# A change to a kernel

A Trainium2 kernel in Tile. Each change is traced through the code before it is run; then its result is given, and at the end why.

## The inputs

From the reference program:

~~~python
D_MODEL = 1024
BATCH = 1
SEQ = 1024
DEPTH = 1
DEC_BATCH = 8
DEC_SEQ = 16
PAST_LEN = 512
CHUNK = 64
EPS = 1e-6
SSD_HEADS = 16
SSD_HEAD_DIM = 64
D_SSM = SSD_HEADS * SSD_HEAD_DIM
SSD_GROUPS = 2
D_STATE = 128
CONV_W = 4
D_CONV = D_SSM + 2 * SSD_GROUPS * D_STATE
FOX_HEADS = 8
FOX_HEAD_DIM = 64
D_FOX = FOX_HEADS * FOX_HEAD_DIM
Q_BLOCK = 128
D_MIX = D_SSM + D_FOX
SPLIT_SIZES = (D_SSM, D_CONV, SSD_HEADS, D_FOX, D_FOX, D_FOX, FOX_HEADS)
D_IN_PROJ = sum(SPLIT_SIZES)
D_FF = 4 * D_MODEL
kernel_name = "hybrid_ssd_fox_streaming_step"
_first_inputs = setup_inputs
_narrow_inputs = setup_inputs
~~~

The reference program's inputs, by name, type and shape:

~~~text
x_prompt: float32 [1, 1024, 1024]
x_sample: float32 [8, 16, 1024]
cache_k: float32 [1, 8, 512, 8, 64]
cache_v: float32 [1, 8, 512, 8, 64]
cache_logf: float32 [1, 8, 512, 8]
state_ssm: float32 [1, 8, 16, 64, 128]
state_conv: float32 [1, 8, 3, 1536]
norm1_w: float32 [1, 1024]
w_in: float32 [1, 1024, 4120]
conv_w: float32 [1, 4, 1536]
conv_b: float32 [1, 1536]
dt_bias: float32 [1, 16]
A_log: float32 [1, 16]
D_skip: float32 [1, 16]
ssd_norm_w: float32 [1, 1024]
f_bias: float32 [1, 8]
q_norm_w: float32 [1, 64]
k_norm_w: float32 [1, 64]
w_out: float32 [1, 1536, 1024]
norm2_w: float32 [1, 1024]
w_up: float32 [1, 1024, 4096]
w_down: float32 [1, 4096, 1024]
~~~

## The kernel

This version passes the check below. Parts that the changes do not touch are left out, as marked.

~~~python
from contextlib import ExitStack, contextmanager
import concourse.bass as bass
import concourse.tile as tile
from concourse import mybir
F32 = mybir.dt.float32
BF16 = mybir.dt.bfloat16
F32R = mybir.dt.float32r
I32 = mybir.dt.int32
AF = mybir.ActivationFunctionType
ALU = mybir.AluOpType
AX = mybir.AxisListType
PSUM = bass.MemoryType.PSUM
DRAM = bass.MemoryType.DRAM
P = 128
D_MODEL = 1024
SEQ = 1024
NB = 8
TS = 16
PAST = 512
T = SEQ + NB * TS
NT = T // P
NTP = SEQ // P
TB = 384
NTB = T // TB
KD = D_MODEL // P
HS = 16
HF = 8
DF = 4096
EPS = 1e-6
NEG = -1e30
NS = 2
MS = 5
NX = 5
MA = 2
MB = 0
FS = 6.0
M1 = 7
GS = 1
GB = 2
MY = 2
SB = 4
XB = 1
NF = DF // 256
TC = T // 4
NC = 2
ORDER = (1, 2, 5, 6, 7, 3, 4)
class Parts:
    def __init__(self, hi, lo):
        self.hi, self.lo = hi, lo
    def __getitem__(self, i):
        part, k = i
        return self.hi[:, k] if part == 0 else self.lo[k // 2][:, k % 2]
class Trunk:
    def __init__(self, nc, tc, I, O):
        self.nc, self.tc, self.I, self.O = nc, tc, I, O
        self.n = 0
    def pool(self, name, bufs=1, side="left", space=None):
        kw = dict(name=name, bufs=bufs, reuse_waits="tile")
        if space is not None:
            kw["space"] = space
        else:
            kw["side"] = side
        g = self.tc.tile_pool(**kw)
        return g
    def t(self, pool, shape, dt, tag, bufs=None):
        self.n += 1
        kw = {} if bufs is None else {"bufs": bufs}
        return pool.tile(shape, dt, tag=tag, name=f"{tag}_{self.n}", **kw)
    def psum(self, tag):
        if tag == "t" and self.turn:
            tag = self.turn[0]
            self.turn = self.turn[::-1]
        return self.t(self.pp[tag], [P, 512], F32, tag)
    @contextmanager
    def later(self, by=1000000):
        self.tc.cur_priority += by
        try:
            yield
        finally:
            self.tc.cur_priority -= by
    def rsqrt(self, pool, v, out, n):
# ... lines 82 to 89 left out
        for it in range(3):
            nc.vector.tensor_tensor(a, y, y, op=ALU.mult)
            nc.vector.tensor_tensor(a, a, xh, op=ALU.mult)
            nc.vector.scalar_tensor_tensor(out if it == 2 else y, a, 1.5, y, op0=ALU.add, op1=ALU.mult)
    def split(self, src, n, raw_pool, pool, tag, bufs, lo="v"):
        nc = self.nc
        raw = self.t(raw_pool, [P, n], F32, "wraw")
        nc.sync.dma_start(raw, src)
        w = self.t(pool, [P, 2, n], F32R, tag, bufs)
        nc.scalar.activation(w[:, 0, :], raw, AF.Copy)
        eng = nc.vector if lo == "v" else nc.gpsimd
        eng.tensor_tensor(w[:, 1, :], raw, w[:, 0, :].bitcast(F32), op=ALU.subtract)
        return w
    def mm(self, out, lhsT, rhs, start, stop):
        self.nc.tensor.matmul(out, lhsT, rhs, start=start, stop=stop)
    def consts(self):
        nc, I = self.nc, self.I
# ... lines 107 to 141 left out
    def params(self):
        nc, I, cp = self.nc, self.I, self.cp
        nc.sync.dma_start(self.bias24, I["bias24"].partition_broadcast(P))
        self.dsk = self.t(cp, [P, 8], F32, "dsk")
        nc.sync.dma_start(self.dsk, I["dsk"])
        self.snw = self.t(cp, [P, 8], F32, "snw")
        nc.sync.dma_start(self.snw, I["snw"])
        nc.vector.tensor_scalar(self.snw, self.snw, 0.5, None, op0=ALU.mult)
        self.w2 = self.t(self.cp0, [P, KD], F32, "w2")
        nc.sync.dma_start(self.w2, I["n2w"])
    def hi_tile(self, tb, dt):
        return self.t(self.xa if tb == 0 else self.xp, [P, KD, TB], dt, f"xh{tb}", 1)
    def lo_tile(self, tb, i, dt):
        return self.t(self.xa if tb == 0 else self.xp, [P, 2, TB], dt, f"xl{tb}{i}", 1)
    def load_x(self, tb, pr):
        nc, I = self.nc, self.I
# ... lines 158 to 197 left out
        nc, I, O, c = self.nc, self.I, self.O, self.c
# ... lines 199 to 298 left out
    def gates(self):
        nc, I, O, c = self.nc, self.I, self.O, self.c
        with self.pool("g1", 1) as p:
            N = NT * 24
# ... lines 303 to 326 left out
    def scans(self):
        nc, I, c = self.nc, self.I, self.c
        cp, dp = self.cp, self.dp
        with self.pool("sc1", 1) as p:
# ... lines 331 to 419 left out
            nc.sync.dma_start(self.nckTd, nT)
    def put_row(self, k, r, src):
        d = {"q1": self.QS, "k1": self.KS}.get(k)
        if d is None:
            d = self.rows[k][:, r, :, :]
        else:
            d = d[:, d.shape[1] - 4 + r, :].rearrange("h (i t) -> h i t", t=P)
        self.nc.sync.dma_start(d.rearrange("h i t -> i h t"), src)
    def product(self, ps, ws, xh):
        for k in range(KD):
            w = ws[k // 4]
            o = (k % 4) * P
            self.mm(ps[:, :TB], w[:, 0, o:o + P], xh[0, k], k == 0, False)
            self.mm(ps[:, :TB], w[:, 0, o:o + P], xh[1, k], False, False)
            self.mm(ps[:, :TB], w[:, 1, o:o + P], xh[0, k], False, k == KD - 1)
    def dense_in(self, order):
        nc, I, O, c = self.nc, self.I, self.O, self.c
        p = self.dtmp
        for cb in order:
# ... lines 439 to 475 left out
            yield 11.7
    def dense_z(self, tbs):
        nc, I = self.nc, self.I
        for cb in range(8):
# ... lines 480 to 491 left out
    def fox_operands(self, g, h, n, p, bufs, x="", big=None):
# ... lines 493 to 495 left out
        for w, src in (("k", self.KS[2 * g + h]), ("q", self.QS[2 * g + h])):
# ... lines 497 to 511 left out
    def fox_max(self):
# ... lines 513 to 523 left out
        for g in range(4):
            for h in range(2):
                r = self.fox_operands(g, h, 1, p, 1)
                for bank in (((0, 0), (2, 0)), ((1, 0), (5, 1)), ((3, 0),), ((4, 0),), ((4, 1), (6, 1)),
# ... lines 528 to 531 left out
                    for i, a in bank:
                        W = (i + 1) * P
# ... lines 534 to 573 left out
    def fox_prompt(self):
# ... lines 575 to 577 left out
        for g in range(4):
# ... lines 579 to 587 left out
            for h in range(2):
                if g == 2 and h == 1:
                    big = self.hi_tile(1, F32R).rearrange("p k t -> p (k t)")
                    big = [big[:, i * SEQ:(i + 1) * SEQ] for i in range(3)]
                    big.append(self.t(self.xp, [P, T], F32R, "r1b", 1)[:, 0:SEQ])
                    ops.append(self.fox_operands(g, h, 2, None, 1, "", big))
                else:
                    s = 1 - h if g == 3 else h
                    ops.append(self.fox_operands(g, h, 2, (self.fxr, self.fx2)[s], 1, str(s)))
            ol = []
            for a in range(2):
                ol.append(self.t(p, [P, 2, 512], F32, "ol", 2))
                for h in range(2):
                    nc.sync.dma_start(ol[a][64 * h:64 * h + 64, 1],
                                      self.lid[2 * g + h, 4 * a:4 * a + 4, :].rearrange("i t -> (i t)").partition_broadcast(64))
            for h in range(2):
                x, y = slice(64 * h, 64 * h + 64), slice(64 - 64 * h, 128 - 64 * h)
                r, v = ops[h], vs[h]
                for a in range(2):
                    o, li = ol[a][:, 0], ol[a][:, 1]
                    po = self.psum("mo"[a])
                    J = 4 * a + 4
                    for j in range(J):
# ... lines 611 to 624 left out
                        if n % 2 == 0:
                            nc.vector.tensor_copy(eh[:, 0, w], ps[:, w])
                        nc.vector.tensor_tensor(eh[:, 1, w], ps[:, w], eh[:, 0, w].bitcast(F32), op=ALU.subtract)
                        q = slice(lo - 512 * a, 512)
                        both = v[:, j].rearrange("p a d -> p (a d)")
# ... lines 630 to 634 left out
                    if h == 1:
                        nc.vector.tensor_tensor(o, o, li, op=ALU.mult)
                        st = self.t(p, [P, 2, 512], F32R, "st", 2)
                        nc.scalar.activation(st[:, 0, :], o, AF.Copy)
                        nc.vector.tensor_tensor(st[:, 1, :], o, st[:, 0, :].bitcast(F32), op=ALU.subtract)
                        if g == 3:
                            self.mo.append(st)
                            continue
                        for tb, t0, f0, n0 in ((0, 0, 0, 384), (1, 0, 384, 128)) if a == 0 else ((1, 128, 0, 256), (2, 0, 256, 256)):
                            nc.scalar.dma_start(self.mFd[g][tb][:, :, t0:t0 + n0], st[:, :, f0:f0 + n0].bitcast(F32))
    def fox_sample(self):
        nc, I, c = self.nc, self.I, self.c
        p = self.fsp
        if True:
# ... lines 649 to 682 left out
            for b in range(NB):
# ... lines 684 to 687 left out
                D = self.t(p, [P, PAST + P], F32, "D")
# ... lines 689 to 727 left out
            for g in range(4):
                st = self.t(p, [P, 2, P], F32R, "st", 2)
                nc.scalar.activation(st[:, 0], oS[:, g], AF.Copy)
                nc.vector.tensor_tensor(st[:, 1], oS[:, g], st[:, 0].bitcast(F32), op=ALU.subtract)
                nc.sync.dma_start(self.mFd[g][2][:, :, TB - P:TB], st.bitcast(F32))
            yield 0.1
    def ssd_load(self, g, ch, sx, nb):
        nc, p = self.nc, self.sp
        acsT = self.acsTd.rearrange("(c h) t -> c h t", h=HS)
        M = self.t(p, [P, 8, P], F32, "M", 3)
        nc.sync.dma_start(M, acsT[ch, 8 * g:8 * g + 8, :].partition_broadcast(P))
        bt = self.t(p, [P, P], F32, "bt", 2)
        nc.sync.dma_start(bt, self.bcD[g][ch])
        ct = self.t(self.sps if sx else p, [P, P], F32, "ct" + sx, nb)
        nc.sync.dma_start(ct, self.bcD[2 + g][ch])
        x = self.t(p, [P, 4, P], F32, "x", 2)
        nc.sync.dma_start(x, self.xD[g][ch].rearrange("b p t -> p b t"))
        return M, bt, ct, x
    def ssd_diag(self, g, ch, sx, nb, st=None):
# ... lines 747 to 749 left out
        E = None
        if smp:
            E = self.t(self.sps, [P, 4, P], F32, "E" + sx, nb)
# ... lines 753 to 755 left out
            nc.scalar.activation(E, E, AF.Exp)
        elif st is not None:
            ch_ = self.t(self.sp2, [P, 8, P], F32, "ch", 2)
            nc.scalar.activation(ch_, M, AF.Exp)
# ... lines 760 to 783 left out
        for j in range(4):
            for e in range(2):
                h = 2 * j + e
                out = pd[64 * e:64 * e + 64, j * P:(j + 1) * P]
                self.mm(out, xd[:, h, :], M[:, h, :], True, st is None)
                if st is not None:
                    self.mm(out, st[:, h * 64:(h + 1) * 64], ch_[:, h, :], False, True)
        y = self.t(self.sps if smp else p, [P, 4, P], F32, "y" + sx, 1 if smp else 2)
# ... lines 792 to 812 left out
    def ssd_sample(self):
        nc, I, O, c, p = self.nc, self.I, self.O, self.c, self.sps
        fl = lambda a: a.rearrange("p a b -> p (a b)")
        for g in range(2):
            y, ct, E, bk, xt = self.ssd_diag(g, NTP, "s", 1)
            D = self.t(self.dp, [NB, 4, TS, 640], F32, f"xbD{g}")
            for n, (src, w, o) in enumerate(((xt, 512, 0), (bk, P, 512))):
                for k, tag in enumerate(("my", "z")):
                    st = fl(self.t(self.mtp, [P, 4, P], F32, tag, 2))[:, 0:w]
                    if k == 0:
                        hi = st
                        nc.scalar.activation(hi.bitcast(F32R), src, AF.Copy)
                    else:
                        nc.gpsimd.tensor_tensor(st.bitcast(F32R), src, hi, op=ALU.subtract)
                    for q in ((k, k + 2), (2 * k, 2 * k + 1))[n]:
                        nc.scalar.dma_start(D[:, q, :, o:o + w], st)
            yield
            for q in range(2):
# ... lines 831 to 842 left out
                for i in range(4):
                    b = 4 * q + i
                    ts = slice(b * TS, (b + 1) * TS)
                    o4 = po.rearrange("p (j x) -> p j x", x=P)[:, :, 32 * i + TS * (i % 2):32 * i + TS * (i % 2) + TS]
                    nc.vector.tensor_tensor(E[:, :, ts], o4, E[:, :, ts], op=ALU.mult)
                ts = slice(q * 64, q * 64 + 64)
                nc.vector.tensor_tensor(y[:, :, ts], y[:, :, ts], E[:, :, ts], op=ALU.add)
                for i in range(4):
                    b = 4 * q + i
                    if b % 2 == 0:
                        S = self.t(p, [P, 640], F32R, "xb", XB)
# ... lines 854 to 881 left out
    def norm_ssd(self, tb, tag):
# ... lines 883 to 892 left out
        for g in range(2):
            rb = self.t(p, [P, TB], F32, f"rb{g}", 1)
            self.bcast_tok(p, rv[:, 3 * g:3 * g + 3], rb, tag, [self.t(p, [P, 4, P], F32R, x, 2)[:, 0:3] for x in ("z", "my")])
            for i in (2 * g, 2 * g + 1):
                ys = []
                for j in range(2):
                    k = 2 * i + j
                    ys.append(self.t(p, [P, 4, P], F32, "z", 2).rearrange("p a b -> p (a b)")[:, 0:TB])
                    nc.vector.scalar_tensor_tensor(ys[j], self.yz[i][:, j], self.snw[:, k:k + 1], rb, op0=ALU.mult, op1=ALU.mult)
                m.lo.append(self.lo_tile(tb, i, F32R))
                for j in range(2):
                    k = 2 * i + j
                    nc.scalar.activation(m[0, k], ys[j], AF.Copy)
                    nc.vector.tensor_tensor(m[1, k], ys[j], m[0, k].bitcast(F32), op=ALU.subtract)
    def out_ssd(self, tb):
        nc = self.nc
        mx = self.ms[tb]
        if tb == 1:
            self.x21, self.x22 = self.hi_tile(0, F32), [self.lo_tile(0, i, F32) for i in range(4)]
            x2 = Parts(self.x21, self.x22)
            self.x2 = [None] + [[x2[part, k] for k in range(KD)] for part in range(2)]
        for m in range(KD):
            xx = self.t(self.dz, [P, TB], F32, "zr", 2) if tb == 0 else self.x2[tb][m]
# ... lines 916 to 928 left out
    def out_fox(self):
# ... lines 930 to 932 left out
        for tb in range(NTB):
            tags = (("ka1", "kb1", "qa1"), ("qb1", "eh", "eh"), ("eh", "eh", "ol", "ol"))[tb]
            mf.append([])
            for k, tag in enumerate(tags):
                f = F32 if tag == "ol" else F32R
                m = self.t(self.fx2 if tag[1:] in ("a1", "b1") else self.fxp, [P, 2, 512], f, tag, {"eh": 4, "ol": 2}.get(tag, 1))
                m = m[:, :, 0:P if k == 3 else TB]
                src = self.mFd[k][tb][:, :, TB - P:TB] if k == 3 else self.mFd[k][tb]
                nc.sync.dma_start(m if tag == "ol" else m.bitcast(F32), src)
                mf[tb].append([(m.bitcast(F32R) if tag == "ol" else m, 0)])
        a, b = self.mo
        mf[0].append([(a[:, :, 0:TB], 0)])
        mf[1].append([(a[:, :, TB:512], 0), (b[:, :, 0:256], 128)])
        mf[2][3].insert(0, (b[:, :, 256:512], 0))
        mf[2][3][1] = (mf[2][3][1][0], 256)
        accs = [self.t(self.mtp, [P, TB], F32, f"rb{tb}", 1) for tb in range(2)]
        self.room = self.t(self.xap, [P, 2, 2 * TC], F32, "XA60")
        self.diag = self.t(self.xap, [P, 3, TB], F32R, "XA50")
        accs.append(self.room[:, 0, 0:TB])
        self.accs = accs
        for tbs in ((0, 1), (2,)):
            for m in range(KD):
                w = self.split(self.I["wof"][m], 512, self.wr, self.wp, "w", 4, "v")
                for tb in tbs:
                    xx, acc = self.x2[tb][m], accs[tb]
                    if tb == 0:
# ... lines 959 to 961 left out
                    for k in range(4):
                        o = k * P
                        for i, (x, t) in enumerate(mf[tb][k]):
                            out = ps[:, t:t + x.shape[2]]
                            self.mm(out, w[:, 0, o:o + P], x[:, 0, :], k == 0, False)
                            self.mm(out, w[:, 0, o:o + P], x[:, 1, :], False, False)
                            self.mm(out, w[:, 1, o:o + P], x[:, 0, :], False, k == 3 and i == len(mf[tb][k]) - 1)
                    with self.later(-1010000):
                        nc.vector.tensor_tensor(xx, ps[:, :TB], xx, op=ALU.add)
                        nc.gpsimd.dma_start(self.x2r[m][:, tb * TB:(tb + 1) * TB], xx)
                        if m == 0:
                            nc.scalar.activation(acc, xx, AF.Square)
                        else:
                            sq = self.t(self.mtp, [P, 4, P], F32, ("z", "my")[n % 2], 2).rearrange("p a b -> p (a b)")[:, 0:TB]
                            nc.scalar.activation(sq, xx, AF.Square)
                            nc.vector.tensor_tensor(acc, acc, sq, op=ALU.add)
            if tbs[0] == 0:
                with self.later(-1010000):
                    rb = self.norm2(tbs)
                self.XA = {i: self.block("A", i) for i in (1, 2, 3, 0)}
                with self.later(-1010000):
                    self.made_a = self.chain("A", ((0, (1, 2)), (1, (0, 3))), rb, self.XA)
                    self.rb = rb
    def norm2(self, tbs):
        nc = self.nc
        N = 3 * len(tbs)
        if N == 6:
            p, ps = self.mtp, self.psum("t")
        else:
            p, banks = self.x2p, self.bank2()
            ps = banks[:, 0]
        for n, tb in enumerate(tbs):
            for j in range(3):
                self.mm(ps[:, 3 * n + j:3 * n + j + 1], self.accs[tb][:, j * P:(j + 1) * P], self.c["ones"][:, 0:1], True, True)
        v = self.t(p, [P, 6], F32, "v", 1)[:, 0:N]
        rv = self.t(p, [P, 6], F32, "rv", 1)[:, 0:N]
        nc.vector.tensor_scalar(v, ps[:, 0:N], 1.0 / D_MODEL, EPS, op0=ALU.mult, op1=ALU.add)
        self.rsqrt(p, v, rv, N)
        rbs = []
        for n, tb in enumerate(tbs):
            if N == 6:
                rb = self.t(p, [P, TB], F32, f"rb{tb}", 1)
                self.bcast_tok(p, rv[:, 3 * n:3 * n + 3], rb, "om"[tb],
                               [self.t(p, [P, 4, P], F32R, x, 2)[:, 0:3] for x in ("z", "my")])
            else:
                rb = self.room[:, 1, 0:TB]
                self.bcast_tok(p, rv, rb, None, [self.diag[:, i].rearrange("p (a b) -> p a b", b=P) for i in range(2)], banks[:, 1])
            if N == 6:
                self.nc.scalar.activation(self.room[:, tb, TB:TB + TB - TC], rb[:, TC:TB], AF.Copy)
            rbs.append(rb)
        return rbs
    def chain(self, part, blocks, rbs, X):
        nc = self.nc
        pin = self.tc.keep_in_program_order
        lo = []
        for tb, ops in blocks:
            for p in range(KD // 2):
                src = self.pieces(part, p // 2, tb % 2)[p % 2]
                for k in (2 * p, 2 * p + 1):
                    x = self.x2[tb][k][:, 0:TC]
                    pin(nc.vector.scalar_tensor_tensor(x, x, self.w2[:, k:k + 1], rbs[tb][:, 0:TC], op0=ALU.mult, op1=ALU.mult))
                t = X[ops[p // 2]][p % 2]
                nc.scalar.activation(t[:, 0], src, AF.Copy)
                lo.append((t, src))
                if len(lo) > 1:
                    self.lo_part(*lo.pop(0))
        return self.lo_part(*lo.pop(0))
    def lo_part(self, t, src):
        return self.tc.keep_in_program_order(
            self.nc.vector.tensor_tensor(t[:, 1], src, t[:, 0].bitcast(F32), op=ALU.subtract))
    def scaled_rest(self, tb, rb):
        for k in range(KD):
            self.nc.vector.scalar_tensor_tensor(self.g3[:, k, (TB - TC) * tb:(TB - TC) * (tb + 1)], self.x2[tb][k][:, TC:TB],
                                                self.w2[:, k:k + 1], rb, op0=ALU.mult, op1=ALU.mult)
    def pieces(self, part, half, c):
        if (part, c) == ("B", 0):
            return [self.x22[2 * half + i][:, :, 0:TC] for i in range(2)]
        x = {("A", 0): self.x20, ("A", 1): self.x21, ("B", 1): self.g3}[part, c]
        return [x[:, 4 * half + 2 * i:4 * half + 2 * i + 2, 0:TC] for i in range(2)]
    def block(self, part, i):
        return [self.place(part, i, j, F32R) for j in range(2)]
    def place(self, part, i, j, dt):
        return self.t(self.xap if part == "A" else self.xbp, [P, 2, 2, TC], dt, f"X{part}{i or 4}{j}")
    def operand(self, part, i, X):
        nc = self.nc
        b11, b12 = self.pieces(part, 0, 0), self.pieces(part, 0, 1)
        b21, b22 = self.pieces(part, 1, 0), self.pieces(part, 1, 1)
        src, minus = {1: (b11, None), 2: (b21, None), 0: (b12, None), 3: (b22, None),
                      5: (b11, (b12, b11)), 6: (b11, (b22, b11)), 7: (b12, (b22, b12)), 4: (b21, (b21, b11))}[i]
        for j in range(2):
            if minus is not None:
                self.tc.keep_in_program_order(nc.vector.tensor_tensor(src[j], minus[0][j], minus[1][j], op=ALU.subtract))
            hi, lo = X[j][:, 0], X[j][:, 1]
            nc.scalar.activation(hi, src[j], AF.Copy)
            nc.vector.tensor_tensor(lo, src[j], hi.bitcast(F32), op=ALU.subtract)
    def bank2(self):
        return self.t(self.pd, [P, 2, 512], F32, "D", 4)
    def raws(self, load, n, raw=None, plain=False):
        a = {}
        for ij, pool, tag in ((0, self.wr, "wraw"), (1, self.wr, "wraw"), (2, self.wr, "wraw"), (3, self.wr, "wraw") if plain else (3, self.wr2, "a22")):
            a[ij] = raw[ij] if raw is not None and ij < 3 else self.t(pool, [P, 512], F32, tag)[:, 0:n]
            nc = self.nc
            nc.sync.dma_start(a[ij], load(ij))
        return a[0], a[1], a[2], a[3]
    def parts(self, src, n, w=None):
        nc = self.nc
        if w is None:
            w = self.t(self.wp, [P, 2, 512], F32R, "w", 4)
        nc.scalar.activation(w[:, 0, 0:n], src, AF.Copy)
        nc.vector.tensor_tensor(w[:, 1, 0:n], src, w[:, 0, 0:n].bitcast(F32), op=ALU.subtract)
        return w
    def weights(self, load, n, raw=None, pin=lambda x: x):
        a11, a12, a21, a22 = self.raws(load, n, raw)
        v = self.nc.vector
        yield 1, self.parts(a11, n)
        yield 2, self.parts(a12, n)
        s1 = self.t(self.wr2, [P, 512], F32, "s1", 1)[:, 0:n]
        pin(v.tensor_tensor(s1, a21, a22, op=ALU.add))
        yield 5, self.parts(s1, n)
        s2 = self.t(self.wr2, [P, 512], F32, "s2", 1)[:, 0:n]
        v.tensor_tensor(s2, s1, a11, op=ALU.subtract)
        yield 6, self.parts(s2, n)
        pin(v.tensor_tensor(a21, a11, a21, op=ALU.subtract))
        yield 7, self.parts(a21, n)
        v.tensor_tensor(a12, a12, s2, op=ALU.subtract)
        yield 3, self.parts(a12, n)
        yield 4, self.parts(a22, n)
    def strassen(self, load, nk, rhs, ev, after=None, raw=None, pre=None, **kw):
        for i, w in self.weights(load, nk * P, raw, **kw):
            if i == 1 and pre is not None:
                pre()
            ps = self.bank2()
            for part in range(2):
                for k in range(nk):
                    hi, lo = rhs(i, part, k)
                    o = slice(k * P, (k + 1) * P)
                    out = ps[:, part, 0:TC]
                    self.mm(out, w[:, 0, o], hi, k == 0, False)
                    self.mm(out, w[:, 0, o], lo, False, False)
                    self.mm(out, w[:, 1, o], hi, False, k == nk - 1)
            ev(i, ps[:, :, 0:TC])
            if after is not None:
                after(i)
    def squared(self, h):
        nc = self.nc
        nc.scalar.activation(h, h, AF.Relu)
        nc.scalar.activation(h, h, AF.Square)
    def hidden_out(self, f, hb, ts, n):
        nc = self.nc
        def put(slot, x):
            go = lambda: nc.gpsimd.dma_start(self.Hd[f][:, slot], x)
            self.late.append(go) if f == NF - 1 else go()
        sub = lambda o, a, b: nc.vector.tensor_tensor(o, a, b, op=ALU.subtract)
        H = lambda b: hb[b]
        if n == 0:
            put(0, H(0))
        elif n == 3:
            put(2, H(3))
        elif n == 1:
            sub(ts[0], H(1), H(0))
            put(3, ts[0])
            sub(ts[1], H(3), ts[0])
            put(4, ts[1])
            sub(ts[2], H(3), H(1))
            put(5, ts[2])
        else:
            put(1, H(2))
            sub(ts[3], H(2), ts[1])
            put(6, ts[3])
    def up_plain(self, f, A, B):
        nc, I = self.nc, self.I
        halves = lambda part, i, dt: [self.place(part, i, j, dt) for j in range(2)]
        hb = [x[:, j] for x in halves("B", (6, 7)[f], F32) for j in range(2)]
        if f:
            ws = [x.rearrange("p a b t -> p (a b t)")[:, 0:1024].rearrange("p (a b) -> p a b", a=2)
                  for x in [self.place("A", i, 1, F32R) for i in (5, 6)] + halves("A", 7, F32R)]
        else:
            ws = [None] * 4
        a = [self.parts(x, 512, w) for x, w in zip(self.raws(lambda ij: I["wu"][f, ij], 512, plain=True), ws)]
        for part, X in enumerate((A, B)):
            if f:
                groups = (((0, 0), (0, 1)), ((1, 0), (1, 1)))
            else:
                groups = (((0, 0), (1, 0)), ((0, 1), (1, 1)))
            for group in groups:
                banks = self.bank2()
                order = [(n, half, j) for half in range(2) for j in range(2) for n in range(2)]
                if f:
                    order.sort()
                for n, half, j in order:
                    row, col = group[n]
                    ps = banks[:, n, 0:TC]
                    w, x = a[2 * row + half], X[((1, 2), (0, 3))[col][half]][j]
                    for k in range(2):
                        o = slice((2 * j + k) * P, (2 * j + k + 1) * P)
                        self.mm(ps, w[:, 0, o], x[:, 0, k], half == j == k == 0, False)
                        self.mm(ps, w[:, 0, o], x[:, 1, k], False, False)
                        self.mm(ps, w[:, 1, o], x[:, 0, k], False, half == j == k == 1)
                    if half == j == 1:
                        h = hb[2 * row + col][:, part]
                        nc.scalar.activation(h, ps, AF.Relu)
                        nc.scalar.activation(h, h, AF.Square)
            yield
        ts = [x[:, j] for x in halves("B", 5, F32) for j in range(2)]
        for n in (0, 3, 1, 2):
            self.hidden_out(f, hb, ts, n)
        yield
    def up(self, f):
        nc, I = self.nc, self.I
        if f % 2 == 0:
            hb = self.t(self.x2p, [P, 4, 2, TB], F32, "x20")[:, :, :, 0:TC]
        else:
            hb = self.t(self.xa, [P, 4, 2, TB], F32, "xh0", 1)[:, :, :, 0:TC]
        ts = [self.lo_tile(0, j, F32)[:, :, 0:TC] for j in range(4)]
        add = lambda o, a, b: nc.vector.tensor_tensor(o, a, b, op=ALU.add)
        h = [hb[:, b] for b in range(4)]
        def done(n):
            self.squared(h[n])
            self.hidden_out(f, h, ts, n)
        def ev(i, ps):
            if i == 1:
                nc.scalar.activation(h[0], ps, AF.Copy)
                nc.scalar.activation(h[1], ps, AF.Copy)
            elif i == 2:
                add(h[0], ps, h[0])
                done(0)
            elif i == 5:
                nc.scalar.activation(h[3], ps, AF.Copy)
# ... lines 1190 to 1193 left out
                add(h[1], h[1], h[3])
                add(h[3], h[3], h[2])
                done(3)
            elif i == 3:
                add(h[1], ps, h[1])
                done(1)
            else:
                add(h[2], ps, h[2])
                done(2)
        def rhs(i, part, k):
            x = (self.XA, self.XB)[part][i][k // 2]
            return x[:, 0, k % 2], x[:, 1, k % 2]
        self.strassen(lambda ij: I["wu"][f, ij], 4, rhs, ev)
    def mlp(self):
        XA, XB = self.XA, {}
        self.XB = XB
        self.late = []
        for i in (1, 2, 0, 3):
            XB[i] = self.block("B", i)
        first, second = (self.up_plain(f, XA, XB) for f in range(2))
        next(first)
        next(second)
        with self.later(-1010000):
            rb, = self.norm2((2,))
            made_b = self.chain("B", ((2, (1, 2)),), {2: rb}, XB)
        for ins, tbs in ((self.made_a, (0, 1)), (made_b, (2,))):
            with self.tc.issue_after(ins.ins):
                for tb in tbs:
                    self.scaled_rest(tb, self.room[:, tb, TB:TB + TB - TC] if tb < 2 else rb[:, TC:TB])
        for i in (0, 3):
            self.operand("B", i, XB[i])
        next(first)
        next(first)
        next(second)
        for i in (5, 6, 4, 7):
            XA[i] = self.block("A", i)
            self.operand("A", i, XA[i])
        next(second)
        for i in (5, 6, 7, 4):
            XB[i] = self.block("B", i)
            self.operand("B", i, XB[i])
        for f in range(NC, NF):
            self.up(f)
    def hidden(self, f, i):
        n = ORDER.index(i)
        n = 2 * n + f % 4 if f % 4 < 2 else 7 * (f % 4) + n
        h = self.hs[f, i] = self.place("AB"[n // 2 % 2], ORDER[n // 4], n % 2, F32R)
        self.nc.gpsimd.dma_start(h[:, 1].bitcast(F32), self.Hd[f][:, (1, 2, 3, 5, 6, 7, 4).index(i)])
    def hidden_parts(self, f, i):
        nc = self.nc
        self.parted.add((f, i))
        h = self.hs[f, i]
        raw = h[:, 1].bitcast(F32)
        nc.scalar.activation(h[:, 0], raw, AF.Copy)
        nc.vector.tensor_tensor(h[:, 1], raw, h[:, 0].bitcast(F32), op=ALU.subtract)
    def yrows(self, q, x):
        y = self.y[q]
        for r in range(2):
            v = x(2 * q + r).rearrange("p (b t) -> p b t", t=TB)
            for c, d, o in ((0, v[:, 0, 0:TC], y[r][0][:, 0]), (0, v[:, 2, 0:TC], y[r][0][:, 1]),
                            (1, v[:, 1, 0:TC], y[r][1][:, 0]),
                            (1, v[:, :, TC:TB], y[r][1][:, 1].rearrange("p (b t) -> p b t", t=TB - TC))):
                yield r, c, d, o
    def load_y(self, q, eng):
        for r, c, d, o in self.yrows(q, lambda m: self.x2r[m]):
            eng.dma_start(o, d)
    def down(self, q, fs, first, last, after, **kw):
        nc, O = self.nc, self.O
        if first and q == 3:
            self.a2[q] = self.t(self.al, [P, 2, TC], F32, "a23")
        y, a2 = self.y[q], self.a2[q]
        raw = None
        if first and q == 0:
            r = self.t(self.al, [P, 2, TC], F32, "a23").rearrange("p a t -> p (a t)")
            raw = [self.t(self.al, [P, 256], F32, "a11"), r[:, 0:256], r[:, 256:512]]
        add = lambda o, a: nc.vector.tensor_tensor(o, a, o, op=ALU.add)
        def both(rc, a):
            if q in self.yw:
                o = self.yw[q]
                add(o[:, :, 1] if rc == "r" else o[:, 1], a.unsqueeze(1).to_broadcast([P, 2, 2, TC]))
            else:
                for j in range(2):
                    add(y[j][1] if rc == "r" else y[1][j], a)
        def out(r0, c0):
            if last:
                for r, c, d, o in self.yrows(q, lambda m: O["yT"][m * P:(m + 1) * P, :]):
                    if (r, c) == (r0, c0):
                        nc.sync.dma_start(d, o)
        def ev(i, ps):
            if i == 1:
                add(y[0][0], ps)
                if first:
                    nc.scalar.activation(a2, ps, AF.Copy)
                else:
                    add(a2, ps)
            elif i == 2:
                add(y[0][0], ps)
                out(0, 0)
            elif i == 5:
                both("r", ps)
            elif i == 6:
                add(a2, ps)
                if last:
                    add(y[0][1], a2)
                    both("c", a2)
            elif i == 7:
                both("c", ps)
                out(1, 1)
            elif i == 3:
                add(y[0][1], ps)
                out(0, 1)
            else:
                add(y[1][0], ps)
                out(1, 0)
        def rhs(i, part, k):
            h = self.hs[fs[k], i]
            assert (fs[k], i) in self.parted, (q, fs, fs[k], i)
            return h[:, 0, part], h[:, 1, part]
        ks = slice(fs[0] * P, (fs[-1] + 1) * P)
        self.strassen(lambda ij: self.I["wd"][q, ij, :, ks], len(fs), rhs, ev, after, raw, **kw)
    def mlp_down(self):
        self.hs = {}
        steps = [(0, 0, 1), (1, 0, 2), (2, 0, 3), (3, 0, 3), (0, 2, 4), (1, 3, 5), (2, 4, 6), (3, 4, 7), (0, 5, 8), (1, 6, 9),
                 (2, 7, 10), (3, 8, 11), (0, 9, 12), (1, 10, 12), (2, 11, 13), (3, 12, 15), (0, 13, 15), (2, 14, 15), (1, 13, 15)]
        end = {f: n for n, (q, a, b) in enumerate(steps) for f in range(a, b + 1)}
        nc = self.nc
        parts = [self.t(self.x2p, [P, KD, TC], F32, "g3")] + [self.t(p, [P, KD * TB], F32, n) for p, n in ((self.x2p, "x20"), (self.xa, "xh0"))]
        parts[1:] = [p.rearrange("p (a t) -> p a t", t=TC)[:, 0:KD + 2] for p in (x[:, 0:(KD + 2) * TC] for x in parts[1:])]
        self.yw = {q: p[:, 0:KD].rearrange("p (r c t) n -> p r c t n", r=2, c=2) for q, p in enumerate(parts)}
        self.y = {q: [[y[:, r, c] for c in range(2)] for r in range(2)] for q, y in self.yw.items()}
        lo = [self.lo_tile(0, j, F32)[:, :, 0:TC] for j in range(4)]
        self.y[3] = [lo[0:2], lo[2:4]]
        self.a2 = {q: self.t(self.al, [P, 2, TC], F32, f"a2{q}") for q in (0,)}
        for q in (1, 2):
            self.a2[q] = parts[q][:, KD:KD + 2]
        self.load_y(0, nc.sync)
        for i in ORDER:
            for f in range(2):
                self.hidden(f, i)
        for put in self.late:
            put()
        for i in ORDER:
            self.hidden(2, i)
        for i in ORDER:
            self.hidden(3, i)
        self.load_y(2, nc.gpsimd)
        self.load_y(3, nc.gpsimd)
        begin = {f: min(n for n, (q, a, b) in enumerate(steps) if a <= f <= b) for f in range(NF)}
        coming = [(f, i) for f in (2, 3) for i in ORDER]
        self.parted = set()
        for i in ORDER:
            for f in range(2):
                self.hidden_parts(f, i)
        wait = []
        for n, (q, a, b) in enumerate(steps):
            def after(i):
                wait.append([])
                for f in range(NF - 4):
                    if end[f] == n:
                        self.hidden(f + 4, i)
                        wait[-1].append((f + 4, i))
                if len(wait) > 4:
                    coming.extend(wait.pop(0))
                coming.sort(key=lambda fi: (begin[fi[0]], ORDER.index(fi[1])))
                for _ in range(2 if len(coming) > 3 else 1):
                    if coming:
                        self.hidden_parts(*coming.pop(0))
            kw = {}
            if n in (1, 2):
                kw["pin"] = self.tc.keep_in_program_order
            if n == 1:
                kw["pre"] = lambda: self.load_y(1, nc.sync)
            self.down(q, list(range(a, b + 1)), n < 4, b == NF - 1, after, **kw)
    def beside(self, a, b, n):
        for _ in a:
            for _ in range(n):
                next(b, None)
            yield
    def weave(self, dense, chain):
        for _ in chain:
            pass
        with self.later():
            for _ in dense:
                pass
    def build(self):
        nc, tc, I, O = self.nc, self.tc, self.I, self.O
        from itertools import chain
        with ExitStack() as es:
            self.cp0 = es.enter_context(self.pool("const0"))
            c1 = ExitStack()
            self.cp = cp = c1.enter_context(self.pool("const1", 1))
            self.dp = dp = es.enter_context(self.tc.tile_pool(name="dram", bufs=1, space=DRAM))
            sb, s3, s12 = ExitStack(), ExitStack(), ExitStack()
            pb = sb.enter_context(self.pool("psb", 2, space=PSUM))
            pt = s3.enter_context(self.pool("pst", 1, space=PSUM))
            self.turn = "tc"
            pc = s12.enter_context(self.pool("psc", 2, space=PSUM))
            self.pp = {"d": pb, "t": pt, "c": pt, "s": pc, "o": pc}
            ld = lambda pl, nm, shape, src: (lambda t: (nc.sync.dma_start(t, src), t)[1])(self.t(pl, shape, F32, nm))
            self.rstd1 = self.t(cp, [P, NT], F32, "rstd1")
            self.dt = self.t(cp, [P, NT, HS], F32, "dt")
# ... lines 1395 to 1406 left out
            self.mFd = [[self.t(dp, [P, 2, TB], F32, f"mFd{g}{tb}") for tb in range(NTB)] for g in range(4)]
            ws, xas, xs = ExitStack(), ExitStack(), ExitStack()
            self.wp = ws.enter_context(self.pool("w", 4, "right"))
            self.wr = ws.enter_context(self.pool("wr", 3, "right"))
            self.xa = xas.enter_context(self.pool("xa", 1, "right"))
            self.xp = xs.enter_context(self.pool("xh", 1, "right"))
            self.r1b = self.t(self.xp, [P, T], F32, "r1b")
            self.cF = self.t(cp, [P, NTP, HF], F32, "cF")
            self.nlc = self.t(cp, [P, NTP, HF], F32, "nlc")
            self.qkTd = self.t(dp, [P, 2, 4, P], F32, "qkTd")
            sc = ExitStack()
            self.c2 = sc.enter_context(self.pool("c2", 1))
            self.lf = self.t(self.c2, [P, NT, HF], F32, "lf")
            self.acs = self.t(self.c2, [P, NT, HS], F32, "acs")
# ... lines 1421 to 1426 left out
            self.turn = ""
            pc = s3.enter_context(self.pool("ps1", 1, space=PSUM))
            self.pp = {"d": pb, "t": pt, "u": pc, "s": pc, "o": pc, "c": pt, "m": pc}
            p3, sps, p4, fx_, fm, fr_ = (ExitStack() for _ in range(6))
            self.dz = p4.enter_context(self.pool("dz", 1, "right"))
            mt = ExitStack()
            self.mtp = mt.enter_context(self.pool("mt", 1))
            self.fmp = fm.enter_context(self.pool("fm", 1, "right"))
            fx = self.fox_max()
            with self.pool("dx", 1, "right") as self.dtmp, self.pool("fs", 2) as self.fsp:
                self.cwh = ld(self.dtmp, "cwh", [P, 12, 4], I["cw"])
                self.cbh = ld(self.dtmp, "cbh", [P, 12], I["cb"])
# ... lines 1439 to 1446 left out
                nc.gpsimd.dma_start(O["sconv_o"], self.scv)
            self.sp = p3.enter_context(self.pool("ssd", 2))
            self.sp2 = p3.enter_context(self.pool("ssc", 2))
            self.sps = sps.enter_context(self.pool("sps", 2))
            self.mtags = "um"
            with self.later():
                self.dense_z((0,))
                self.dense_z((1, 2))
# ... lines 1455 to 1457 left out
            for ch in range(NTP):
                for g in range(2):
                    self.ssd(g, ch, st[g])
                    for _ in range(NS):
                        next(smp, None)
                    if ch == MS and g == 1:
                        for _ in smp:
                            pass
                        sps.close()
                        self.fxs = fr_.enter_context(self.pool("fxs", 1, "right"))
                    for _ in range(NX):
                        next(fx, None)
                if ch == MA:
                    for _ in fx:
                        pass
                    fm.close()
                    self.fxr = fr_.enter_context(self.pool("fxr", 1, "right"))
                if MB <= ch < MB + 3:
                    self.mix_ssd(next(mixes))
                    if ch == MB + 2:
                        self.norm_ssd(0, "m")
            p3.close()
            self.fxp = fx_.enter_context(self.pool("fx", 2))
            self.fx2 = fx_.enter_context(self.pool("fx2", 1))
            fp = self.fox_prompt()
            def some_fox(step):
                while step > 0:
                    u = next(fp, None)
                    if u is None:
                        break
                    step -= u
# ... lines 1489 to 1494 left out
            for _ in fp:
                pass
            with self.later():
                for tb in range(NTB):
                    self.out_ssd(tb)
            fr_.close()
            p4.close()
            xs.close()
            self.x2p = xas.enter_context(self.pool("x2", 1, "right"))
            self.x20 = self.t(self.x2p, [P, KD, TB], F32, "x20")
            self.x2[0] = [self.x20[:, k] for k in range(KD)]
            self.g3 = self.t(self.x2p, [P, KD, TC], F32, "g3")
            xo, xb = ExitStack(), ExitStack()
            self.xap = xo.enter_context(self.pool("XA", 1, "right"))
            with self.later():
                self.out_fox()
            fx_.close()
# ... lines 1512 to 1514 left out
            sb.close()
            self.pd = es.enter_context(self.pool("psD", 4, space=PSUM))
            self.wr2 = es.enter_context(self.pool("wr2", 2))
            self.al = es.enter_context(self.pool("AL", 1))
            self.xbp = xb.enter_context(self.pool("XB", 1))
            with self.later():
                self.mlp()
            with self.later():
                self.mlp_down()
            xb.close()
# ... lines 1525 to 1527 left out
def layout(inp):
    import numpy as np
    g = {k: np.asarray(v) for k, v in inp.items()}
    a = {}
# ... lines 1532 to 1534 left out
    oz, oc, od, oq, ok, ov, of = 0, 1024, 2560, 2576, 3088, 3600, 4112
    gs = []
    for i in range(4):
# ... lines 1538 to 1540 left out
        m = np.concatenate(cols, 1)
        gs.append(m.reshape(KD, P, -1).transpose(1, 0, 2).reshape(P, -1))
    a["wq0"] = gs[0]
    a["wq"] = np.stack(gs[1:])
# ... lines 1545 to 1566 left out
OUTS = {"yT": (D_MODEL, T), "kx": (NT, P, 512), "vx": (NT, P, 512), "lf": (P, NT, HF), "pssm": (P, 1024),
        "sssm": (NB, P, 1024), "pconv": (P, 12, 3), "sconv_o": (P, 12, NB, 3)}
def kernel(**inputs):
    import numpy as np
    import concourse.bacc as _bacc
    from concourse.bass_utils import run_bass_kernel_spmd as _run
    nc = _bacc.Bacc("TRN2", target_bir_lowering=False, num_devices=1)
    arrays = layout(inputs)
    I = {k: nc.dram_tensor("in_" + k, v.shape, mybir.dt.from_np(v.dtype), kind="ExternalInput").ap()
         for k, v in arrays.items()}
    O = {k: nc.dram_tensor("out_" + k, s, F32, kind="ExternalOutput").ap() for k, s in OUTS.items()}
    with tile.TileContext(nc, schedule_with_timeline_sim=True) as tc:
        Trunk(nc, tc, I, O).build()
    res = _run(nc, [{"in_" + k: v for k, v in arrays.items()}], core_ids=[0]).results[0]
# ... lines 1581 to 1596 left out
~~~

## The check

Each version is built for the chip and then run in the instruction-level simulator with its race detector on. The run must end, and the outputs must be finite and agree with the reference within bounds. A version can fail by a data race, a semaphore race, a deadlock, NaN or inf, wrong values, a read of memory that it has not written, or a refusal by the build. The simulator fills memory that was never written with NaN and refuses most reads of bytes that still belong to an earlier tile. Tile gives a tile its slot at its first write; tiles of one tag take their slots in the order in which the code first writes them, while other ready work may be reordered; a deadlock over slots is found when the kernel is built.

## Change 1, to the kernel above

~~~diff
--- before.py
+++ after.py
@@ -1041,6 +1041,8 @@
     def block(self, part, i):
         return [self.place(part, i, j, F32R) for j in range(2)]
     def place(self, part, i, j, dt):
+        if part == "A" and i in (5, 6):
+            i, j = 5 + j, i - 5
         return self.t(self.xap if part == "A" else self.xbp, [P, 2, 2, TC], dt, f"X{part}{i or 4}{j}")
     def operand(self, part, i, X):
         nc = self.nc
@@ -1050,7 +1052,8 @@
                       5: (b11, (b12, b11)), 6: (b11, (b22, b11)), 7: (b12, (b22, b12)), 4: (b21, (b21, b11))}[i]
         for j in range(2):
             if minus is not None:
-                self.tc.keep_in_program_order(nc.vector.tensor_tensor(src[j], minus[0][j], minus[1][j], op=ALU.subtract))
+                with self.tc.issue_after(self.made_b.ins):
+                    nc.vector.tensor_tensor(src[j], minus[0][j], minus[1][j], op=ALU.subtract)
             hi, lo = X[j][:, 0], X[j][:, 1]
             nc.scalar.activation(hi, src[j], AF.Copy)
             nc.vector.tensor_tensor(lo, src[j], hi.bitcast(F32), op=ALU.subtract)
@@ -1070,18 +1073,21 @@
         nc.scalar.activation(w[:, 0, 0:n], src, AF.Copy)
         nc.vector.tensor_tensor(w[:, 1, 0:n], src, w[:, 0, 0:n].bitcast(F32), op=ALU.subtract)
         return w
-    def weights(self, load, n, raw=None, pin=lambda x: x):
+    def weights(self, load, n, raw=None, behind=None):
         a11, a12, a21, a22 = self.raws(load, n, raw)
         v = self.nc.vector
         yield 1, self.parts(a11, n)
         yield 2, self.parts(a12, n)
         s1 = self.t(self.wr2, [P, 512], F32, "s1", 1)[:, 0:n]
-        pin(v.tensor_tensor(s1, a21, a22, op=ALU.add))
+        with ExitStack() as es:
+            if behind is not None:
+                es.enter_context(self.tc.issue_after(behind))
+            v.tensor_tensor(s1, a21, a22, op=ALU.add)
         yield 5, self.parts(s1, n)
         s2 = self.t(self.wr2, [P, 512], F32, "s2", 1)[:, 0:n]
         v.tensor_tensor(s2, s1, a11, op=ALU.subtract)
         yield 6, self.parts(s2, n)
-        pin(v.tensor_tensor(a21, a11, a21, op=ALU.subtract))
+        v.tensor_tensor(a21, a11, a21, op=ALU.subtract)
         yield 7, self.parts(a21, n)
         v.tensor_tensor(a12, a12, s2, op=ALU.subtract)
         yield 3, self.parts(a12, n)
@@ -1162,7 +1168,7 @@
                         nc.scalar.activation(h, ps, AF.Relu)
                         nc.scalar.activation(h, h, AF.Square)
             yield
-        ts = [x[:, j] for x in halves("B", 5, F32) for j in range(2)]
+        ts = [x[:, j] for x in halves("B", 5 + f, F32) for j in range(2)]
         for n in (0, 3, 1, 2):
             self.hidden_out(f, hb, ts, n)
         yield
@@ -1215,8 +1221,8 @@
         next(second)
         with self.later(-1010000):
             rb, = self.norm2((2,))
-            made_b = self.chain("B", ((2, (1, 2)),), {2: rb}, XB)
-        for ins, tbs in ((self.made_a, (0, 1)), (made_b, (2,))):
+            self.made_b = self.chain("B", ((2, (1, 2)),), {2: rb}, XB)
+        for ins, tbs in ((self.made_a, (0, 1)), (self.made_b, (2,))):
             with self.tc.issue_after(ins.ins):
                 for tb in tbs:
                     self.scaled_rest(tb, self.room[:, tb, TB:TB + TB - TC] if tb < 2 else rb[:, TC:TB])
@@ -1245,7 +1251,7 @@
         h = self.hs[f, i]
         raw = h[:, 1].bitcast(F32)
         nc.scalar.activation(h[:, 0], raw, AF.Copy)
-        nc.vector.tensor_tensor(h[:, 1], raw, h[:, 0].bitcast(F32), op=ALU.subtract)
+        self.h_lo.append(nc.vector.tensor_tensor(h[:, 1], raw, h[:, 0].bitcast(F32), op=ALU.subtract))
     def yrows(self, q, x):
         y = self.y[q]
         for r in range(2):
@@ -1312,7 +1318,7 @@
         ks = slice(fs[0] * P, (fs[-1] + 1) * P)
         self.strassen(lambda ij: self.I["wd"][q, ij, :, ks], len(fs), rhs, ev, after, raw, **kw)
     def mlp_down(self):
-        self.hs = {}
+        self.hs, self.h_lo = {}, []
         steps = [(0, 0, 1), (1, 0, 2), (2, 0, 3), (3, 0, 3), (0, 2, 4), (1, 3, 5), (2, 4, 6), (3, 4, 7), (0, 5, 8), (1, 6, 9),
                  (2, 7, 10), (3, 8, 11), (0, 9, 12), (1, 10, 12), (2, 11, 13), (3, 12, 15), (0, 13, 15), (2, 14, 15), (1, 13, 15)]
         end = {f: n for n, (q, a, b) in enumerate(steps) for f in range(a, b + 1)}
@@ -1359,9 +1365,8 @@
                     if coming:
                         self.hidden_parts(*coming.pop(0))
             kw = {}
-            if n in (1, 2):
-                kw["pin"] = self.tc.keep_in_program_order
             if n == 1:
+                kw["behind"] = self.h_lo[2 * len(ORDER) - 1].ins
                 kw["pre"] = lambda: self.load_y(1, nc.sync)
             self.down(q, list(range(a, b + 1)), n < 4, b == NF - 1, after, **kw)
     def beside(self, a, b, n):
~~~

### Trace

**Step 1. The diff in order.**
- `place`: for part "A" with i in (5, 6), the pair becomes `i, j = 5 + j, i - 5`, which permutes tags XA50, XA51, XA60 and XA61 among all callers.
- `operand`: the subtraction loses `keep_in_program_order` and gains `issue_after(self.made_b.ins)`.
- `weights`: `pin` is replaced by `behind`, which wraps only the s1 add; the a21 subtraction becomes free.
- `up_plain`: `ts` moves from B5 to `5 + f`, so f=1 uses XB60 and XB61.
- `mlp`: `made_b` becomes an attribute.
- `hidden_parts`: appends to `self.h_lo`.
- `mlp_down`: creates `h_lo`; step 1 passes `behind`, and step 2 passes nothing.

**Step 2. The tag map, worked by hand.** (A,5,0) becomes i=5, j=0: XA50. (A,5,1) becomes i=6, j=0: XA60. (A,6,0) becomes i=5, j=1: XA51. (A,6,1) becomes i=6, j=1: XA61. The map is one-to-one, so `block("A", 5)` takes XA50 and XA60, and `block("A", 6)` takes XA51 and XA61. No two operands of the products collide. The shapes from `place` are all [P,2,2,288], so the sizes do not change.

**Step 3. Who else uses these tags?** `out_fox` makes `self.room` with the literal tag "XA60" and `self.diag` with the literal "XA50"; both bypass `place`. The pool is `self.pool("XA", 1, "right")`, so each tag has one slot. `up_plain` with f=1 takes `[self.place("A", i, 1, F32R) for i in (5, 6)] + halves("A", 7, F32R)`. Before the change these were XA51, XA61, XA70 and XA71, disjoint from room and diag. After it, place(A,5,1) is XA60 and place(A,6,1) is XA61. So ws[0] of the second plain block now shares its only slot with room.

**Step 4. Is room dead when ws[0] is first written?** In code order `mlp` runs `next(first)`, then `next(second)`, then `norm2((2,))`, the chain and `scaled_rest`. The write of ws[0] is inside `next(second)`: `self.parts(x, 512, w)` begins with `nc.scalar.activation(w[:, 0, 0:n], src, AF.Copy)`.

Room is accessed after that point:
- `accs.append(self.room[:, 0, 0:TB])` makes accs[2] a view of room, and `norm2((2,))` reads it by `self.mm(..., self.accs[tb][:, j * P:(j + 1) * P], ...)`.
- `rb = self.room[:, 1, 0:TB]` is filled there and read by the chain.
- `scaled_rest` reads `self.room[:, tb, TB:TB + TB - TC]` for tb 0 and 1, and rb for tb 2.

Room's release needs all of these, and ws[0]'s first write must wait for that release.

**Step 5. Could the scheduler simply run norm2 first?** It has the higher priority through `later(-1010000)`, and its input accs[2] comes from `out_fox`, so the question is whether it needs anything from `next(second)`. Its PSUM comes from `p, banks = self.x2p, self.bank2()`, tag "D" with 4 buffers. Count the D tiles in code order:
- `next(first)`, part A: two groups, D1 and D2.
- `next(second)`, part A: two groups, D3 and D4.
- `norm2((2,))`: D5.

Tiles of one tag are first written in code order, so D5 cannot be first written before D3 and D4 are, whatever the priority.

**Step 6. What does D3's first write need?** For f=1 the order is sorted, so the first matmul has n=0, half=0, j=0. The group's first entry is (0,0), hence `w = a[2 * row + half]` = a[0], which is the tile in ws[0] on XA60. That matmul is D3's first write.

The circle is now:
- D3's first matmul reads a[0] in the new XA60 tile.
- The new XA60 tile waits for room's release.
- Room's release waits for the norm2 matmuls that read accs[2].
- Those matmuls write D5 (`ps = banks[:, 0]`), whose first write follows D3's.

No engine choice breaks it: the four D slots do not help, because the block is the order of first writes and not the number of slots. XA60 has a single buffer, so there is no second slot for ws[0] either.

**Step 7. Could the new tile instead take the slot early and overwrite room?** That would need a release that ignores later accessors. Releases depend on all accessors, and `scaled_rest` and `norm2` name room itself. So this appears as a wait, not as NaN or stale bytes.

**Step 8. ws[1] to ws[3].** XA61, XA70 and XA71 have no earlier tile in the printed lines; they are free at `next(second)`. The later `block("A", 5)` would follow ws[0] on XA60 after the second block's part B, which comes before it in code. Only ws[0] is trapped.

**Step 9. `operand` and made_b.** The first call with `minus` set is for A,5, after `self.made_b` is assigned; B,0 and B,3 have `minus` None. made_b is the vector subtraction returned by `lo_part`, and the subtractions are on vector too, so the edge points backward in code. The subtraction order across operands 5, 6, 4 and 7, which overwrite b11, b22, b21 and b12, still follows from the tracked reads and writes. This closes.

**Step 10. ts on B6 for f=1.** XB60 and XB61 hold `hb` of f=0. Its last reads are in the first generator's third stage, which is `next(first)` twice after the operand loop, before `next(second)` asks for ts. XB[6] follows after that. The order is consistent, and hb of f=1 is on B7, so nothing overlaps.

**Step 11. h_lo and behind.** Before the step loop, 7 × 2 = 14 calls fill `h_lo`, so index 13 exists when n=0 starts; n=1 reads it safely. `down` forwards `behind` through `strassen`'s `**kw` to `weights`, and `pre` is a named argument. The unpinned a21 subtraction keeps its data dependencies: s1 reads a21 before it is overwritten. This closes.

**Step 12. Weighing.** The left-out lines of `out_fox` and `build` do not touch the circle: room, accs, ws and the D order are all printed. The fault does not depend on timing: XA60's second tile needs room to end, and room's last users need a PSUM bank ordered after that tile's consumer. The forecast is that the build finds a deadlock over slots before anything is simulated.

Verdict before the run: it deadlocks (chance of passing: 4 in 100).

### Result

The version deadlocked.

~~~text
DeadlockException: Deadlock detected!
Tile g3_2218_14146 (needed by I-14154, InstDMACopy from kernel.py::1265) is waiting for a slot of tag 'g3' of pool 'x2' (bufs=1); all of that tag's slots are held by g3_1687_9391.
Tile XA60_1826_10230 (needed by I-10242, InstActivation from kernel.py::1073) is waiting for a slot of tag 'XA60' of pool 'XA' (bufs=1); all of that tag's slots are held by XA60_1700_9417.
Tile a22_1926_11236 (needed by I-11237, InstDMACopy from kernel.py::1067) is waiting for a slot of tag 'a22' of pool 'wr2' (bufs=2); all of that tag's slots are held by a22_1876_10748, a22_1901_10992.
Tile w_1877_10750 (needed by I-10751, InstActivation from kernel.py::1073) is waiting for a slot of tag 'w' of pool 'w' (bufs=4); all of that tag's slots are held by w_1818_10110, w_1819_10113, w_1820_10116, w_1821_10119.
Tile wraw_1875_10746 (needed by I-10747, InstDMACopy from kernel.py::1067) is waiting for a slot of tag 'wraw' of pool 'wr' (bufs=3); all of that tag's slots are held by wraw_1830_10234, wraw_1873_10742, wraw_1874_10744.
If the tiles on a line above must be live at the same time, raise bufs= for their tag or give some of them another tag.
  line 1583, in kernel: with tile.TileContext(nc, schedule_with_timeline_sim=True) as tc:
~~~

## Trying a fix

Steps 3 to 6 found this circle. The message's XA60_1826_10230, first written by the activation at line 1073, is the second plain block's `ws[0]`; XA60_1700_9417 is `room`, which `norm2((2,))` still reads. The remap in `place` set it off; the g3, a22, w and wraw lines queue behind it.

~~~diff
--- before.py
+++ after.py
@@ -1141,5 +1141,5 @@
         if f:
             ws = [x.rearrange("p a b t -> p (a b t)")[:, 0:1024].rearrange("p (a b) -> p a b", a=2)
-                  for x in [self.place("A", i, 1, F32R) for i in (5, 6)] + halves("A", 7, F32R)]
+                  for x in halves("A", 6, F32R) + halves("A", 7, F32R)]
         else:
             ws = [None] * 4
~~~

Under the new map `halves("A", 6, F32R)` gives XA51 and XA61, so the four weights regain the slots they had before the change, clear of `room` and `diag`. `block("A", 5)` still takes XA50 and XA60, first written after `norm2((2,))` in code. No tag or space is added. The remaining risk is the dropped pins, `behind` and B6 for `ts`, which this build never reached; their printed dependencies point backward. Chance of passing: 86 in 100.

The patched version passed the check.

The pass confirms that XA51 and XA61 clear the slot deadlock; the patched version was not run on a chip. The patch cures the fault, adds no ordering and gives up no part of the change. It does not prove the dropped pins or `behind` one by one. Giving `room` a tag of its own would also break the circle, for 4,608 more bytes per partition; that was not tried, and the page does not show whether the space is there. That the other four waits queue behind XA60 is an inference.

## Why change 1 failed

Tiles of one tag are first written in code order, as the check's statement says, and a one-slot tag passes on only when its earlier tile has been released. A tile whose consumer must come before the earlier tile's last reader can therefore never be placed. Before the change, `self.place("A", i, 1, F32R)` for i in (5, 6) gave XA51 and XA61, apart from the literal tags of `room` and `diag`.

On a chip. The build stops while the instructions are being ordered, so no program exists and nothing reaches a chip.

The trace in hindsight. The forecast was right, and by the right cause. Steps 3 to 6 decided it.

Step 9 is false in "which overwrite b11, b22, b21 and b12": operand 6 has source b11, with `(b22, b11)` as its operands, so 5 and 6 both overwrite b11, 4 overwrites b21, 7 overwrites b12, and b22 is only read.

The message settles the XA60 wait; the "D" link in steps 5 and 6 rests on the first-write rule, since no "D" line is printed. The pass of the patched version bears out the orders that steps 9 to 11 expect, for this check, since those lines stay in it together. Step 12's sentence about the left-out lines of `out_fox` and `build` cannot be checked from the page; the lines that make the circle are printed.

To carry over. When a helper that builds tags from indices is remapped, recompute the tag at every caller and compare it with tags written as literals elsewhere in that pool. Where two tiles must share a slot, check whether any use of the earlier tile must follow a use of the later one.
